# Tail of the MoE visit pipeline: shorter GpSimd and VectorE loops, a peeled last visit with its own result buffer, and interleaved last down-projection

A Trainium2 kernel in raw Bass, reviewed for correctness before it was run.

## The reference

~~~python
import jax, jax.numpy as jnp
from jax import lax
import numpy as np
D_MODEL = 1024
BATCH = 1
SEQ = 512
DEPTH = 1
D_MIX = D_MODEL
GDN_HEADS = 4
GDN_DK = 128
GDN_DV = 128
GDN_QK = GDN_HEADS * GDN_DK
GDN_V = GDN_HEADS * GDN_DV
GDN_CONV = 4
GDN_CHUNK = 64
CF_CH = D_MIX - GDN_V
CF_KERNEL = 31
N_EXPERTS = 32
TOP_K = 4
D_FF = D_MODEL
SWIGLU_LIMIT = 7.0
SWIGLU_ALPHA = 1.702
MOE_BLOCK = 128
NORM_EPS = 1e-6
OFF_Q = 0
OFF_K = OFF_Q + GDN_QK
OFF_V = OFF_K + GDN_QK
OFF_Z = OFF_V + GDN_V
OFF_B = OFF_Z + GDN_V
OFF_A = OFF_B + GDN_HEADS
OFF_CF = OFF_A + GDN_HEADS
IN_COLS = OFF_CF + 2 * CF_CH
kernel_name = "hybrid_gdn_conformer_moe_block"
def _rmsnorm(x, w):
    xf = x.astype(jnp.float32)
    y = xf * lax.rsqrt(jnp.mean(xf * xf, axis=-1, keepdims=True) + NORM_EPS)
    return (y * w.astype(jnp.float32)).astype(x.dtype)
def _layernorm(x, w, b):
    xf = x.astype(jnp.float32)
    mu = jnp.mean(xf, axis=-1, keepdims=True)
    xc = xf - mu
    y = xc * lax.rsqrt(jnp.mean(xc * xc, axis=-1, keepdims=True) + NORM_EPS)
    return (y * w.astype(jnp.float32) + b.astype(jnp.float32)).astype(x.dtype)
def _gated_rmsnorm(o, w, z):
    of = o.astype(jnp.float32)
    y = of * lax.rsqrt(jnp.mean(of * of, axis=-1, keepdims=True) + NORM_EPS) * w.astype(jnp.float32)
    return (y * jax.nn.silu(z.astype(jnp.float32))).astype(z.dtype)
def _l2norm(t):
    return t * lax.rsqrt(jnp.sum(t * t, axis=-1, keepdims=True) + NORM_EPS)
def _causal_dwconv(x, w):
    width, ch = w.shape
    return lax.conv_general_dilated(
        x, w[:, None, :].astype(x.dtype), window_strides=(1,), padding=[(width - 1, 0)],
        dimension_numbers=("NWC", "WIO", "NWC"), feature_group_count=ch)
def _chunked_gated_delta_rule(q, k, v, g, beta):
    f32 = jnp.float32
    b, s, h, dk = q.shape
    dv = v.shape[-1]
    c = GDN_CHUNK
    n = s // c
    q = q.astype(f32) * (dk ** -0.5)
    k, v, g, beta = k.astype(f32), v.astype(f32), g.astype(f32), beta.astype(f32)
    def chunks(t):
        return t.reshape(b, n, c, h, -1).transpose(0, 3, 1, 2, 4)
    q, k, v = chunks(q), chunks(k), chunks(v)
    g = g.reshape(b, n, c, h).transpose(0, 3, 1, 2)
    beta = beta.reshape(b, n, c, h).transpose(0, 3, 1, 2)
    g = jnp.cumsum(g, axis=-1)
    causal = jnp.tril(jnp.ones((c, c), dtype=bool))
    strict = jnp.tril(jnp.ones((c, c), dtype=bool), k=-1)
    diff = g[..., :, None] - g[..., None, :]
    decay = jnp.exp(jnp.where(causal, diff, -jnp.inf))
    kb = k * beta[..., None]
    vb = v * beta[..., None]
    a_strict = jnp.where(strict, jnp.einsum("bhncd,bhnmd->bhncm", kb, k) * decay, 0.0)
    lower = jnp.eye(c, dtype=f32) + a_strict
    rhs = jnp.concatenate([vb, kb * jnp.exp(g)[..., None]], axis=-1)
    sol = lax.linalg.triangular_solve(lower, rhs, left_side=True, lower=True, unit_diagonal=True)
    u_val = sol[..., :dv]
    w_key = sol[..., dv:]
    intra = jnp.einsum("bhncd,bhnmd->bhncm", q, k) * decay
    q_dec = q * jnp.exp(g)[..., None]
    k_tail = k * jnp.exp(g[..., -1:] - g)[..., None]
    g_tot = jnp.exp(g[..., -1])
    xs = tuple(jnp.moveaxis(t, 2, 0) for t in (u_val, w_key, q_dec, k_tail, intra, g_tot))
    def step(state, inp):
        u_c, w_c, qd_c, kt_c, in_c, gt_c = inp
        v_new = u_c - jnp.einsum("bhcd,bhde->bhce", w_c, state)
        o_c = jnp.einsum("bhcd,bhde->bhce", qd_c, state) + jnp.einsum("bhcm,bhme->bhce", in_c, v_new)
        state = state * gt_c[..., None, None] + jnp.einsum("bhcd,bhce->bhde", kt_c, v_new)
        return state, o_c
    state0 = jnp.zeros((b, h, dk, dv), f32)
    _, o = lax.scan(step, state0, xs)
    return o.transpose(1, 0, 3, 2, 4).reshape(b, s, h, dv)
def _moe(xn, w_router, b_router, w_gate_up, b_gate_up, w_down, b_down):
    b, s, d = xn.shape
    t = b * s
    xt = xn.reshape(t, d)
    logits = (xt @ w_router + b_router).astype(jnp.float32)
    top_val, top_idx = lax.top_k(logits, TOP_K)
    gates = jax.nn.softmax(top_val, axis=-1)
    p = t * TOP_K
    e_flat = top_idx.reshape(p).astype(jnp.int32)
    tok_flat = jnp.arange(p, dtype=jnp.int32) // TOP_K
    g_flat = gates.reshape(p)
    order = jnp.argsort(e_flat)
    e_s, tok_s, g_s = e_flat[order], tok_flat[order], g_flat[order]
    counts = jnp.bincount(e_s, length=N_EXPERTS).astype(jnp.int32)
    padded = ((counts + MOE_BLOCK - 1) // MOE_BLOCK) * MOE_BLOCK
    start = jnp.cumsum(counts) - counts
    pend = jnp.cumsum(padded)
    pstart = pend - padded
    dest = pstart[e_s] + (jnp.arange(p, dtype=jnp.int32) - start[e_s])
    n_blocks = -(-p // MOE_BLOCK) + N_EXPERTS
    rows = n_blocks * MOE_BLOCK
    row_tok = jnp.full((rows,), t, jnp.int32).at[dest].set(tok_s)
    row_gate = jnp.zeros((rows,), jnp.float32).at[dest].set(g_s)
    blk_start = jnp.arange(n_blocks, dtype=jnp.int32) * MOE_BLOCK
    blk_exp = jnp.minimum(jnp.searchsorted(pend, blk_start, side="right"), N_EXPERTS - 1)
    x_pad = jnp.concatenate([xt, jnp.zeros((1, d), xt.dtype)], axis=0)
    xb = x_pad[row_tok].reshape(n_blocks, MOE_BLOCK, d)
    def expert_block(args):
        x_blk, e = args
        hid = x_blk @ w_gate_up[e] + b_gate_up[e]
        gate, up = hid[:, :D_FF], hid[:, D_FF:]
        gate = jnp.minimum(gate, SWIGLU_LIMIT)
        up = jnp.clip(up, -SWIGLU_LIMIT, SWIGLU_LIMIT)
        glu = gate * jax.nn.sigmoid(SWIGLU_ALPHA * gate)
        return ((up + 1.0) * glu) @ w_down[e] + b_down[e]
    yb = lax.map(expert_block, (xb, blk_exp))
    weighted = yb.reshape(rows, d).astype(jnp.float32) * row_gate[:, None]
    y = jax.ops.segment_sum(weighted, row_tok, num_segments=t + 1)[:t]
    return y.astype(xn.dtype).reshape(b, s, d)
def setup_inputs(seed: int = 0) -> dict:
    key = jax.random.key(seed)
    ks = jax.random.split(key, 20)
    f32 = jnp.float32
    nrm = lambda k, shape, sc: jax.random.normal(k, shape, f32) * sc
    return {
        "x": jax.random.normal(ks[0], (BATCH, SEQ, D_MODEL), f32),
        "attn_norm_w": 1.0 + nrm(ks[1], (DEPTH, D_MODEL), 0.02),
        "w_in": nrm(ks[2], (DEPTH, D_MODEL, IN_COLS), D_MODEL ** -0.5),
        "gdn_conv_w": nrm(ks[3], (DEPTH, GDN_CONV, 2 * GDN_QK + GDN_V), GDN_CONV ** -0.5),
        "gdn_a_log": jnp.log(jax.random.uniform(ks[4], (DEPTH, GDN_HEADS), f32, 1.0, 16.0)),
        "gdn_dt_bias": nrm(ks[5], (DEPTH, GDN_HEADS), 0.1),
        "gdn_norm_w": 1.0 + nrm(ks[6], (DEPTH, GDN_DV), 0.02),
        "cf_dw_w": nrm(ks[7], (DEPTH, CF_KERNEL, CF_CH), CF_KERNEL ** -0.5),
        "cf_dw_b": nrm(ks[8], (DEPTH, CF_CH), 0.02),
        "cf_ln_w": 1.0 + nrm(ks[9], (DEPTH, CF_CH), 0.02),
        "cf_ln_b": nrm(ks[10], (DEPTH, CF_CH), 0.02),
        "w_out": nrm(ks[11], (DEPTH, D_MIX, D_MODEL), D_MIX ** -0.5),
        "ffn_norm_w": 1.0 + nrm(ks[12], (DEPTH, D_MODEL), 0.02),
        "w_router": nrm(ks[13], (DEPTH, D_MODEL, N_EXPERTS), D_MODEL ** -0.5),
        "b_router": nrm(ks[14], (DEPTH, N_EXPERTS), 0.01),
        "w_gate_up": nrm(ks[15], (DEPTH, N_EXPERTS, D_MODEL, 2 * D_FF), D_MODEL ** -0.5),
        "b_gate_up": nrm(ks[16], (DEPTH, N_EXPERTS, 2 * D_FF), 0.02),
        "w_down": nrm(ks[17], (DEPTH, N_EXPERTS, D_FF, D_MODEL), D_FF ** -0.5),
        "b_down": nrm(ks[18], (DEPTH, N_EXPERTS, D_MODEL), 0.02),
        "final_norm_w": 1.0 + nrm(ks[19], (D_MODEL,), 0.02),
    }
def reference(x, attn_norm_w, w_in, gdn_conv_w, gdn_a_log, gdn_dt_bias, gdn_norm_w,
              cf_dw_w, cf_dw_b, cf_ln_w, cf_ln_b, w_out, ffn_norm_w, w_router, b_router,
              w_gate_up, b_gate_up, w_down, b_down, final_norm_w):
    b, s, _ = x.shape
    for l in range(DEPTH):
        h = _rmsnorm(x, attn_norm_w[l])
        proj = h @ w_in[l]
        qkv = jax.nn.silu(_causal_dwconv(proj[..., OFF_Q:OFF_Z], gdn_conv_w[l]))
        q = _l2norm(qkv[..., :GDN_QK].astype(jnp.float32).reshape(b, s, GDN_HEADS, GDN_DK))
        k = _l2norm(qkv[..., GDN_QK:2 * GDN_QK].astype(jnp.float32).reshape(b, s, GDN_HEADS, GDN_DK))
        v = qkv[..., 2 * GDN_QK:].reshape(b, s, GDN_HEADS, GDN_DV)
        z = proj[..., OFF_Z:OFF_B].reshape(b, s, GDN_HEADS, GDN_DV)
        beta = jax.nn.sigmoid(proj[..., OFF_B:OFF_A].astype(jnp.float32))
        g = -jnp.exp(gdn_a_log[l].astype(jnp.float32)) * jax.nn.softplus(
            proj[..., OFF_A:OFF_CF].astype(jnp.float32) + gdn_dt_bias[l].astype(jnp.float32))
        o = _chunked_gated_delta_rule(q, k, v, g, beta)
        out_a = _gated_rmsnorm(o, gdn_norm_w[l], z).reshape(b, s, GDN_V)
        cf = proj[..., OFF_CF:]
        u = cf[..., :CF_CH] * jax.nn.sigmoid(cf[..., CF_CH:])
        u = _causal_dwconv(u, cf_dw_w[l]) + cf_dw_b[l]
        u = jax.nn.silu(_layernorm(u, cf_ln_w[l], cf_ln_b[l]))
        mix = jnp.concatenate([out_a.astype(x.dtype), u.astype(x.dtype)], axis=-1)
        x = x + mix @ w_out[l]
        x = x + _moe(_rmsnorm(x, ffn_norm_w[l]), w_router[l], b_router[l],
                     w_gate_up[l], b_gate_up[l], w_down[l], b_down[l])
    return _rmsnorm(x, final_norm_w)
_drawn_inputs = setup_inputs
def setup_inputs(seed=0):
    import zlib
    import numpy as np
    out = dict(_drawn_inputs(seed))
    spreads = {}
    factors = {'gdn_dt_bias': 4.383, 'b_gate_up': 5.714, 'b_down': 6.606, 'final_norm_w': 2.831}
    for name, (base, spread) in spreads.items():
        noise = np.random.default_rng([zlib.crc32(name.encode()), seed]).standard_normal(out[name].shape)
        drawn = base * np.exp(spread * noise) if base else spread * noise
        out[name] = __import__('jax').numpy.asarray(drawn.astype(out[name].dtype))
    for name, factor in factors.items():
        out[name] = (out[name] * factor).astype(out[name].dtype)
    return out
~~~

## The kernel before

This version passed the check below.

Parts that the change does not touch are left out, as marked.

~~~python
from contextlib import ExitStack
import concourse.bass as bass
from concourse import mybir
F32 = mybir.dt.float32
I32 = mybir.dt.int32
BF16 = mybir.dt.bfloat16
ALU = mybir.AluOpType
ACT = mybir.ActivationFunctionType
AX_X = mybir.AxisListType.X
P = 128
CHUNK = 64
TOP_K = 4
EPS = 1e-6
LIMIT = 7.0
ALPHA = 1.702
GROUP = 32
GROUPS = 4
CAP = GROUP * GROUPS
STAGES = 4
def block_kernel(nc, x, attn_norm_w, w_in, gdn_conv_w, gdn_a_log, gdn_dt_bias, gdn_norm_w, cf_dw_w, cf_dw_b,
                 cf_ln_w, cf_ln_b, w_out, ffn_norm_w, w_router, b_router, w_gate_up, b_gate_up, w_down,
                 b_down, final_norm_w, out):
    _, SEQ, D = x.shape
    H = gdn_a_log.shape[1]
    DK = gdn_norm_w.shape[1]
    QK = H * DK
    CF = cf_dw_w.shape[2]
    TAPS = cf_dw_w.shape[1]
    CONV = gdn_conv_w.shape[1]
    E = w_router.shape[2]
    T = SEQ // P
    KC = D // P
    CT = CF // P
    TH = T * H
    HALF = D // 2
    QD = D // 4
    PAD = TAPS - 1
    OFF_Z = 3 * QK
    OFF_BA = OFF_Z + QK
    OFF_CF = OFF_BA + 2 * H
    SLOT = 2 * D
    NR_ROWS = SEQ
    PAST = 4 * SEQ
    ROUNDS_MAX = -(-SEQ // CAP)
# ... lines 45 to 49 left out
    with ExitStack() as ctx:
        def sb(name, cols, dt=F32):
            return ctx.enter_context(nc.sbuf_tensor(name, [P, cols], dt))
        def sem(name):
            return ctx.enter_context(nc.semaphore(name))
# ... lines 55 to 118 left out
        LEVELS = [1, 2, 4, 8, 16, 32]
        lmask = {s: consts[:, (8 + i) * P:(9 + i) * P] for i, s in enumerate(LEVELS)}
        lmask1t = consts[:, 16 * P:17 * P]
        epst = consts[:, 14 * P:14 * P + 1]
# ... lines 123 to 136 left out
        PT = take(CT, 52)
# ... lines 138 to 149 left out
        pos = take(T, E)
        slot_gate = take(STAGES, GROUPS)
        rnd = take(8)
        rowf = take(GROUPS)
# ... lines 154 to 160 left out
        S = view(sqbuf, 0, H, P)
        vn = view(sqbuf, SEQ, H, P)
        osb = [view(dslots, CT * (SEQ + PAD) + CT * SEQ + i * SEQ, H, P) for i in range(2)]
        osq = view(dslots, CT * (SEQ + PAD) + CT * SEQ + 2 * SEQ, H, P)
        mixT = [view(dslots, CT * (SEQ + PAD) + CT * SEQ + (3 + i) * SEQ, H, P) for i in range(2)]
        normrow = view(dslots, CT * (SEQ + PAD) + CT * SEQ + 5 * SEQ, P)
        router = take(KC, E)
        assert off[0] <= 2048, off[0]
        lgT = vbuf[:, 0:P]
        GT = vbuf[0:E, :]
        bdn = intra[0:E, 0:D]
        ab_sb = thbuf[:, 0:SEQ]
        prow = qkbuf[0:52, 0:CF]
        xg = view(wq, 0, GROUPS, QD)
        xT = view(wq, CAP * 8, GROUPS, KC * GROUP)
        hidT = view(wq, CAP * 16, GROUPS, 2, KC * GROUP)
        sg = view(zrows, 0, GROUPS, KC * GROUP)
        u2 = view(zrows, CAP * 8, GROUPS, KC * GROUP)
        g2 = view(intra, 0, GROUPS, KC * GROUP)
        actT = view(intra, CAP * 8, GROUPS, KC * GROUP)
        yb = view(rows, 0, GROUPS, QD)
        finw = rows[:, D:2 * D]
        fin = view(hbuf, 0, T, D)
        bank = [ctx.enter_context(nc.psum_tensor(f"bank{i}", [P, 512], F32)) for i in range(8)]
        xn_dram = nc.dram_tensor("xn_rows", [NR_ROWS, D], F32, kind="Internal").ap()
        acc_dram = nc.dram_tensor("acc_rows", [NR_ROWS, D], F32, kind="Internal").ap()
        xn_q = xn_dram.rearrange("r (j n) -> (r j) n", j=4)
        acc_q = acc_dram.rearrange("r (j n) -> (r j) n", j=4)
        x_in = [sem(f"x_in{t}") for t in range(T)]
        xres_in = [sem(f"xres_in{t}") for t in range(T)]
        slot_in = [sem(f"slot_in{i}") for i in range(12)]
        param_in, gate_in, bias_in, late_in, wr_in = (sem(n) for n in
                                                      ("param_in", "gate_in", "bias_in", "late_in", "wr_in"))
        fin_in = [sem(f"fin_in{t}") for t in range(T)]
        acc_out, last_out = sem("acc_out"), sem("last_out")
        xn_out = [sem(f"xn_out{i}") for i in range(2)]
        act_self, dve_self, pool_self = sem("act_self"), sem("dve_self"), sem("pool_self")
        consts_ready, masks_ready = sem("consts_ready"), sem("masks_ready")
        params_turned, params_ready, bias_turned, bias_ready = (sem(n) for n in (
            "params_turned", "params_ready", "bias_turned", "bias_ready"))
# ... lines 201 to 229 left out
        gt_done, gt_copied, bd_done, acc_ready = (sem(n) for n in ("gt_done", "gt_copied", "bd_done", "acc_ready"))
        hot_ready, idx_done, idx_ready, gathered, xt_ready = (sem(n) for n in (
            "hot_ready", "idx_done", "idx_ready", "gathered", "xt_ready"))
        gu_used, hid_ready, g2_ready, sg_ready, act_ready = (sem(n) for n in (
            "gu_used", "hid_ready", "g2_ready", "sg_ready", "act_ready"))
        d_used, y_ready, scattered, y_last = sem("d_used"), sem("y_ready"), sem("scattered"), sem("y_last")
        d_last = [sem(f"d_last{g}") for g in range(GROUPS)]
        fss_ready, fin_ready, pool_step, landed = (sem(n) for n in ("fss_ready", "fin_ready", "pool_step",
                                                                    "landed"))
        router_ready, rows_known = sem("router_ready"), sem("rows_known")
        class Own:
# ... lines 241 to 247 left out
        TILES = [("cf", i // 2, i % 2) for i in range(2 * CT)]
        TILES += [("qkv", i // 3, i % 3) for i in range(3 * H)]
        TILES += [("z", t, 0) for t in range(T)]
        NT = len(TILES)
        Q0 = 2 * CT
        Z0 = Q0 + 3 * H
        CF_A, CF_B = OFF_CF, OFF_CF + CF
        UNITS = [CF_A, CF_B, CF_A + 256, CF_B + 256, 0, QK, 2 * QK, 256, QK + 256, 2 * QK + 256]
        UNIT_OF = {}
# ... lines 257 to 260 left out
        NU = len(UNITS) + 2
        LAST_TILE = {}
# ... lines 263 to 265 left out
        GDN_STEPS = 16
        LAST_ORDER = (0, 2, 3, 1)
        XX_STEPS = 2 * len(LEVELS) - 1
        PER_SLOT = [5, 5, 6]
# ... lines 270 to 283 left out
        PAIRS = [(bank[0], bank[1]), (bank[2], bank[7])]
        BIAS_PAIRS = [(bank[4], bank[5]), (bank[2], bank[3])]
        block = ctx.enter_context(nc.Block())
        @block.sync
        def _(sp):
# ... lines 289 to 296 left out
            for u in range(NU):
# ... lines 298 to 301 left out
                else:
                    c = 4 * (u - NU + 2)
                    src = win[:, c:c + 4, OFF_Z:OFF_Z + QK]
                sp.dma_start(unit_ap(u), src).then_inc(slot_in[u % 8], 16)
            for i in range(4):
                sp.wait_ge(proj_done, LAST_TILE[4 + i] + 1)
                sp.dma_start(view(ring, (4 + i) * SLOT, 2, D), wout[:, 2 * i:2 * i + 2, :]).then_inc(
                    slot_in[4 + i], 16)
            def gate_up(i, c):
                e = i % E
                src = w_gate_up[0, e].rearrange("(p c) n -> p c n", c=KC)[:, c, :]
                sp.dma_start(view(ring, c * SLOT, SLOT), src).then_inc(slot_in[c], 16)
            def down_rows(e, u):
                return w_down[0, e].rearrange("(p c) n -> p c n", c=KC)[:, 2 * u:2 * u + 2, :]
            def down(i, u):
                e = i % E
                sp.dma_start(view(dslots, u * SLOT, 2, D), down_rows(e, u)).then_inc(slot_in[8 + u], 16)
            sp.wait_ge(proj_done, NT)
            for t in range(T):
# ... lines 321 to 327 left out
            for u in range(4):
                if u == 2:
                    sp.wait_ge(gathered, 16 * GROUPS)
                down(0, u)
            sp.wait_ge(route_ready, 1)
# ... lines 333 to 343 left out
            for u in range(4):
                sp.wait_ge(gu_used, m * KC + (KC + 2 * u + 2))
                sp.dma_start(view(ring, u * SLOT, 2, D), down_rows(E - 1, u)).then_inc(slot_in[u], 16)
            sp.wait_ge(scattered, m * (16 * GROUPS) + 32 * GROUPS)
            sp.wait_ge(acc_out, 16 * T)
            for t in range(T):
# ... lines 350 to 355 left out
        def _(pool):
# ... lines 357 to 400 left out
            for j in range(4):
                a = GROUP * j
                own.settle()
                own.mark(nc.gpsimd.memset(past[a:a + GROUP, :], float(PAST + j)))
            own.settle()
            nc.gpsimd.memset(ubuf[:, :, 0:PAD], 0.0).then_inc(masks_ready, 1)
# ... lines 407 to 413 left out
            def mask_decays(h):
                bc = lambda m: m.rearrange("p (o c) -> p o c", o=1).to_broadcast([P, T, P])
                pool.wait_ge(dec_ready, 2 * h + 1)
                nc.gpsimd.tensor_tensor(Dm, Dm, bc(strict), ALU.mult).then_inc(dmask_ready, 1)
# ... lines 418 to 437 left out
            def split(t):
                g, r = Gm[:, t, :], Gr[:, t, :]
                part = lambda k: tgv[:, t, :, k:k + 1].rearrange("p e o -> p (e o)")
                pool.wait_ge(gm_ready, t + 1)
                own.mark(nc.gpsimd.tensor_copy(part(2), g))
# ... lines 443 to 450 left out
            for t in range(T):
                if t == T - 1:
                    split(t - 1)
                pool.wait_ge(xn_ready, t + 1)
                pool.dma_start(xn_dram[t * P:(t + 1) * P, :], xn[:, t % 2, :]).then_inc(xn_out[t % 2], 16)
                if 1 <= t < T - 1:
                    split(t - 1)
            split(T - 1)
            for i in range(2):
                pool.wait_ge(xn_out[i], 16 * T // 2)
            def fetch_rows(now, stage, copies):
                nc.gpsimd.tensor_copy(now[:, :], idx[:, bass.ds(stage * GROUPS, GROUPS)]).then_inc(rows_known, 1)
                pool.wait_ge(rows_known, copies)
                pool.sem_inc(pool_step, 1)
            def gather(g):
                pool.indirect_dma_start(out=xg[:, g, :], out_offset=None, in_=xn_q,
                                        in_offset=bass.IndirectOffsetOnAxis(ap=idx_in[:, g:g + 1], axis=0),
                                        bounds_check=PAST - 1, oob_is_err=False).then_inc(gathered, 16)
            def scatter(g):
                pool.indirect_dma_start(out=acc_q,
                                        out_offset=bass.IndirectOffsetOnAxis(ap=idx_out[:, g:g + 1], axis=0),
                                        in_=yb[:, g, :], in_offset=None, bounds_check=PAST - 1,
                                        oob_is_err=False, compute_op=ALU.add).then_inc(scattered, 16)
            def idle(k, done):
                pool.dma_start(spare[0:1, k * H:(k + 1) * H], gdn_dt_bias[0:1, :]).then_inc(done, 16)
            def full_or_idle(i, full, empty):
                tokens = tokens_left(pool, i)
                with pool.If(tokens > 2 * GROUP):
                    full(2)
                    with pool.If(tokens > 3 * GROUP):
                        full(3)
                    with pool.Else():
                        empty(3)
                with pool.Else():
                    empty(2)
                    empty(3)
            pool.wait_ge(idx_ready, 1)
            fetch_rows(idx_in, 0, 1)
            for g in range(GROUPS):
                gather(g)
            for t in range(T):
                pool.wait_ge(acc_ready, t + 1)
                pool.dma_start(acc_dram[t * P:(t + 1) * P, :], x2[:, t, :]).then_inc(acc_out, 16)
            pool.wait_ge(idx_ready, 2)
            pool.wait_ge(xt_ready, 1)
            fetch_rows(idx_in, 1, 2)
            for g in range(GROUPS):
                gather(g)
            pool.wait_ge(acc_out, 16 * T)
            pool.wait_ge(route_ready, 1)
            m = visits_less_two(pool)
            pool.sem_inc(landed, 1)
            pool.wait_ge(idx_ready, 3)
            pool.wait_ge(xt_ready, 2)
            fetch_rows(idx_in, 2, 3)
            for g in range(GROUPS):
                gather(g)
            with pool.Fori(1, m + 2) as i:
                pool.wait_ge(idx_ready, i + 3)
                pool.wait_ge(xt_ready, i + 2)
                pool.sem_inc(pool_step, 1)
                fetch_rows(idx_in, (i + 2) % STAGES, i * 2 + 2)
                for g in range(2):
                    gather(g)
                full_or_idle(i + 2, gather, lambda g: idle(g - 2, gathered))
                pool.wait_ge(y_ready, i + 1)
                pool.sem_inc(pool_step, 1)
                fetch_rows(idx_out, (i - 1) % STAGES, i * 2 + 3)
                for g in range(2):
                    scatter(g)
                full_or_idle(i - 1, scatter, lambda g: idle(g, scattered))
                pool.wait_ge(scattered, i * (16 * GROUPS))
                pool.sem_inc(landed, 1)
            fetch_rows(idx_out, (E - 1) % STAGES, m * 2 + 6)
            for n, g in enumerate(LAST_ORDER):
                pool.wait_ge(y_last, n + 1)
                pool.sem_inc(pool_step, 1)
                scatter(g)
            pool.wait_ge(gathered, m * (16 * GROUPS) + 64 * GROUPS)
            pool.wait_ge(scattered, m * (16 * GROUPS) + 32 * GROUPS)
        @block.scalar
        def _(act):
            own = Own(act, act_self)
            A = nc.scalar.activation
            act.preload_act_table_set("natural_log_exp_and_others")
            act.dma_start(prow[0:TAPS, :], cf_dw_w[0]).then_inc(param_in, 16)
            act.dma_start(wab, win[:, :, OFF_BA:OFF_BA + 2 * H]).then_inc(gate_in, 16)
            act.dma_start(dtb, gdn_dt_bias[0:1, :].to_broadcast([P, H])).then_inc(gate_in, 16)
            act.dma_start(nA, gdn_a_log[0:1, :].to_broadcast([P, H])).then_inc(gate_in, 16)
            act.wait_ge(consts_ready, 1)
            for t in range(T):
                act.wait_ge(x_in[t], 16)
                own.mark(A(zrows[:, (t % 2) * D:(t % 2) * D + D], xr[:, t, :], ACT.Square,
                           accum_out=ssx[:, t:t + 1]))
                own.settle()
                own.mark(A(rstdx[:, t:t + 1], ssx[:, t:t + 1], ACT.Ln, bias=epst, scale=1.0 / D))
                own.settle()
# ... lines 548 to 553 left out
            for c in range(0, KC, 2):
                act.wait_ge(x_turned, c + 1)
                A(hT[:, c, :], bank[c][:, :], ACT.Copy, scale=PT[:, c % CT, 46 + c // CT:47 + c // CT]
                  ).then_inc(h_act, 1)
            act.wait_ge(ab_done, 1)
            A(ab_sb, bank[3][:, :], ACT.Copy).then_inc(ab_copied, 1)
            act.wait_ge(ab_turned, 1)
            act.wait_ge(gate_in, 48)
# ... lines 562 to 573 left out
            def tile_copy(s):
# ... lines 575 to 583 left out
                elif kind == "qkv":
                    i = 3 * a + b
                    act.wait_ge(proj_done, s + 1)
                    if i >= 2:
                        act.wait_ge(conv_ready, i - 1)
                    A(preb[i % 2][:, CONV - 1:], bank_of(s)[:, :], ACT.Copy).then_inc(proj_act, 1)
                else:
                    act.wait_ge(proj_done, s + 1)
# ... lines 592 to 617 left out
            def gdn(h, k):
# ... lines 619 to 627 left out
                if k == GDN_STEPS - 1:
                    act.wait_ge(uw_done, h + 1)
                    A(uval[:, h, :, :], view(bank[3], 0, T, P), ACT.Copy).then_inc(uw_ready, 1)
                    w = view(bank[4], 0, T, 2, CHUNK)
                    d = wqT[:, h, :, :].rearrange("p (t f) c -> p t f c", f=2)
                    A(d[:, :, 0, 0:CHUNK], w[:, :, 0, :], ACT.Copy).then_inc(uw_ready, 1)
                    A(d[:, :, 1, CHUNK:P], w[:, :, 1, :], ACT.Copy).then_inc(uw_ready, 1)
            for s in range(NT + 1):
                h, steps = gdn_of(s)
# ... lines 637 to 645 left out
                if s == 5:
                    act.wait_ge(bias_turned, 1)
                    A(bgu.rearrange("p a b -> p (a b)"), bank[5][:, :], ACT.Copy).then_inc(bias_ready, 1)
            act.wait_ge(a_ready, H)
            act.dma_start(normrow, gdn_norm_w[0:1, :].to_broadcast([P, P])).then_inc(late_in, 16)
# ... lines 651 to 658 left out
            def o_copy(n):
# ... lines 660 to 664 left out
                A(osb[t % 2][b:b + CHUNK, :, :], view(bank[3 + n % 2], 0, H, P)[ob:ob + CHUNK, :, :],
                  ACT.Copy).then_inc(o_copied, 1)
            def o_rstd(t):
                act.wait_ge(oss_ready, t + 1)
# ... lines 669 to 673 left out
            def mixT_copy(t):
                act.wait_ge(mix_turned, t + 1)
                if t >= 2:
                    act.wait_ge(op_done, t - 1)
                A(mixT[t % 2], view(bank[6], 0, H, P), ACT.Copy).then_inc(mixT_ready, 1)
            def x2_square(t):
                act.wait_ge(x2_ready, t + 1)
# ... lines 681 to 694 left out
            def lgT_copy(t):
                act.wait_ge(lgT_done, t + 1)
                if t >= 1:
                    act.wait_ge(lg_done, t)
                A(lgT, bank[5][:, 0:P], ACT.Copy).then_inc(lgT_copied, 1)
            def top_exp(t):
                act.wait_ge(mx_ready, t + 1)
# ... lines 702 to 745 left out
            act.wait_ge(gt_done, 1)
            A(GT, bank[7][0:E, :], ACT.Copy).then_inc(gt_copied, 1)
            act.wait_ge(route_ready, 1)
            m = visits_less_two(act)
            def results(stage):
                gates = slot_gate.rearrange("p s g -> p (s g)")
                for g in range(GROUPS):
                    ins = A(yb[:, g, :], bank[4 + g // 2][:, (g % 2) * QD:(g % 2 + 1) * QD], ACT.Copy,
                            scale=gates[:, bass.ds(stage * GROUPS + g, 1)])
                ins.then_inc(y_ready, 1)
            def sigmoid_gate(visit):
                act.wait_ge(g2_ready, visit)
                A(sg, g2, ACT.Sigmoid, scale=ALPHA).then_inc(sg_ready, 1)
            act.sem_inc(y_ready, 1)
            sigmoid_gate(1)
            with act.Fori(1, m + 2) as i:
                sigmoid_gate(i + 1)
                act.wait_ge(d_used, i * 4 + 4)
                act.wait_ge(landed, i)
                results((i - 1) % STAGES)
            act.wait_ge(landed, m + 2)
            for g in LAST_ORDER:
                act.wait_ge(d_last[g], 1)
                A(yb[:, g, :], bank[g][:, 0:QD], ACT.Copy,
                  scale=slot_gate[:, (E - 1) % STAGES, g:g + 1]).then_inc(y_last, 1)
            act.dma_start(finw, final_norm_w.rearrange("(o d) -> o d", o=1).to_broadcast([P, D])).then_inc(
                late_in, 16)
            act.preload_act_table_set("natural_log_exp_and_others")
            for t in range(T):
                act.wait_ge(fin_in[t], 16)
                A(zrows[:, (t % 2) * D:(t % 2 + 1) * D], fin[:, t, :], ACT.Square, accum_out=ssx[:, t:t + 1]
                  ).then_inc(fss_ready, 1)
                act.wait_ge(fss_ready, 3 * t + 1)
                A(ssx[:, t:t + 1], ssx[:, t:t + 1], ACT.Ln, bias=epst, scale=1.0 / D).then_inc(fss_ready, 1)
                act.wait_ge(fss_ready, 3 * t + 2)
                A(rstdx[:, t:t + 1], ssx[:, t:t + 1], ACT.Exp, scale=-0.5).then_inc(fss_ready, 1)
        @block.vector
        def _(dve):
            own = Own(dve, dve_self)
            V = nc.vector
            bcm = lambda m: m.rearrange("p (o c) -> p o c", o=1).to_broadcast([P, T, P])
            dve.wait_ge(consts_ready, 1)
            V.tensor_reduce(fold, ident.rearrange("p (j k) -> p k j", j=4)[:, 0:2 * H, :], AX_X, ALU.add
# ... lines 789 to 791 left out
            own.settle()
            own.mark(V.tensor_scalar(PT[:, :, 0:TAPS], PT[:, :, 0:TAPS], 0.5, None, ALU.mult))
            own.mark(V.tensor_scalar(PT[:, :, 32:34], PT[:, :, 32:34], 0.5, None, ALU.mult))
            own.settle()
            dve.sem_inc(params_ready, 1)
            for t in range(T):
                dve.wait_ge(rstdx_ready, t + 1)
                V.tensor_scalar(xr[:, t, :], xr[:, t, :], rstdx[:, t:t + 1], None, ALU.mult).then_inc(xs_ready, 1)
            for c in range(1, KC, 2):
                dve.wait_ge(x_turned, c + 1)
                V.tensor_scalar(hT[:, c, :], bank[c][:, :], PT[:, c % CT, 46 + c // CT:47 + c // CT], None,
                                ALU.mult).then_inc(h_dve, 1)
            dve.wait_ge(ab_turned, 1)
# ... lines 805 to 811 left out
            own.mark(V.tensor_scalar(beta, thb, 0.5, 0.5, ALU.mult, ALU.add))
            own.mark(V.tensor_scalar(ym, ym, 0.0, None, ALU.max))
            own.settle()
            own.mark(V.tensor_scalar(betah, beta, 0.5, None, ALU.mult))
            dve.wait_ge(ab_act, 2)
            own.mark(V.tensor_tensor(ym, ym, yl, ALU.add))
# ... lines 818 to 825 left out
            own.settle()
            dve.sem_inc(gc_ready, 1)
            dve.wait_ge(ab_act, 3)
            V.tensor_tensor(ge, beta, eg, ALU.mult).then_inc(ga_ready, 1)
# ... lines 830 to 895 left out
            def level(h, s):
                dve.wait_ge(p_done, 5 * h + LEVELS.index(s))
                V.tensor_tensor(Pm, view(bank[5], 0, T, P), bcm(lmask[s]), ALU.mult).then_inc(p_ready, 1)
            def level_x(h, s):
# ... lines 900 to 905 left out
            def gdn(h, k):
                if k == 0:
# ... lines 908 to 914 left out
                    dve.wait_ge(diff_ready, 2 * h + 1)
                    V.tensor_scalar(DT, DT, 0.0, None, ALU.min).then_inc(diff_ready, 1)
                if k == 1:
                    dve.wait_ge(egb_ready, h + 1)
# ... lines 919 to 1149 left out
            def xt_turn(visit):
                dve.wait_ge(gathered, visit * (16 * GROUPS))
                V.transpose(xT.rearrange("p g (c s) -> p g c s", c=KC),
                            xg.rearrange("p g (r c) -> p g c r", c=KC)).then_inc(xt_ready, 1)
            gates = slot_gate.rearrange("p s g -> p (s g)")
            STEPS_IDX = 3
            def numbers(base, stage):
                ps = bank[6][:, 0:GROUPS * 5].rearrange("p (g c) -> p g c", c=5)
                s = own.s
# ... lines 1159 to 1185 left out
            for r in range(ROUNDS_MAX):
                own.settle()
                own.mark(V.tensor_scalar(leftf, cnt, float(-r * CAP), 0.0, ALU.add, ALU.max))
                own.settle()
                own.mark(V.tensor_copy(left[:, r * E:(r + 1) * E], leftf))
            own.mark(V.memset(left[:, ROUNDS_MAX * E:], 0))
            own.settle()
            dve.sem_inc(route_ready, 1)
            hot(1)
            dve.wait_ge(hot_ready, 2 * T + 1)
# ... lines 1196 to 1203 left out
            dve.wait_ge(idx_done, 2)
            numbers(own.n, 1)
            own.n += STEPS_IDX
            hot(2)
# ... lines 1208 to 1210 left out
            dve.wait_ge(idx_done, 3)
            numbers(own.n, 2)
            own.n += STEPS_IDX
            hot(3)
            dve.wait_ge(hot_ready, 4 * T + 3)
            lower(3)
            def hid_turn(visit):
                dve.wait_ge(gu_used, visit * KC)
                for g in range(GROUPS):
                    V.transpose(hidT[:, g, :, :].rearrange("p h (c s) -> p h c s", c=KC),
                                bank[g][:, :].rearrange("p (h r c) -> p h c r", h=2, c=KC)).then_inc(hid_ready, 1)
            def act_part(e, visit, base):
                s = own.s
                c = base
                dve.wait_ge(hid_ready, visit * GROUPS)
                def biased(out, half):
                    bias = bgu[:, half * KC:(half + 1) * KC, bass.ds(e, 1)]
                    bias = bias.rearrange("p b o -> p (b o)").rearrange("p (b o) -> p b o", o=1)
                    for g in range(GROUPS):
                        V.tensor_tensor(out[:, g, :].rearrange("p (b s) -> p b s", b=KC),
                                        hidT[:, g, half, :].rearrange("p (b s) -> p b s", b=KC),
                                        bias.to_broadcast([P, KC, GROUP]), ALU.add).then_inc(s, 1)
                biased(g2, 0)
                c = c + GROUPS
                dve.wait_ge(s, c)
                V.tensor_scalar(g2, g2, LIMIT, None, ALU.min).then_inc(g2_ready, 1)
                biased(u2, 1)
                c = c + GROUPS
                dve.wait_ge(s, c)
                V.tensor_scalar(u2, u2, LIMIT, -LIMIT, ALU.min, ALU.max).then_inc(s, 1)
                c = c + 1
                dve.wait_ge(sg_ready, visit)
                V.tensor_tensor(g2, g2, sg, ALU.mult).then_inc(s, 1)
                c = c + 1
                dve.wait_ge(s, c)
                dve.wait_ge(d_used, visit * 4)
                flat = lambda v: v.rearrange("p g n -> p (g n)")
                V.scalar_tensor_tensor(out=flat(actT), in0=flat(u2), scalar=1.0, in1=flat(g2), op0=ALU.add,
                                       op1=ALU.mult).then_inc(act_ready, 1)
            STEPS_ACT = 2 * GROUPS + 2
            LOOP_OWN = STEPS_IDX + STEPS_ACT
            hid_turn(1)
            xt_turn(2)
            act_part(0, 1, own.n)
            own.n += STEPS_ACT
            with dve.Fori(1, m + 2) as i:
                base = (i - 1) * LOOP_OWN + own.n
                dve.wait_ge(idx_done, i + 3)
                dve.wait_ge(rows_known, i * 2 + 1)
                numbers(base, (i + 2) % STAGES)
                e3 = (i + 3) % E
                hot(e3)
                dve.wait_ge(hot_ready, (i + 4) * (T + 1) - 1)
                lower(e3)
                hid_turn(i + 1)
                xt_turn(i + 2)
                act_part(i % E, i + 1, base + STEPS_IDX)
            dve.wait_ge(late_in, 32)
            for t in range(T):
                dve.wait_ge(fss_ready, 3 * t + 3)
                V.scalar_tensor_tensor(out=fin[:, t, :], in0=fin[:, t, :], scalar=rstdx[:, t:t + 1], in1=finw,
                                       op0=ALU.mult, op1=ALU.mult).then_inc(fin_ready, 1)
        @block.tensor
        def _(pe):
            M = nc.tensor.matmul
            TR = nc.tensor.transpose
            pe.wait_ge(consts_ready, 1)
            pe.wait_ge(param_in, 112)
            for j in range(CT):
                ins = TR(view(bank[3], 0, CT, 64)[:, j, 0:50], prow[0:50, j * P:(j + 1) * P], ident[0:50, 0:50])
            ins.then_inc(params_turned, 1)
            for t in range(T):
                pe.wait_ge(xs_ready, t + 1)
                if t == 0:
                    pe.wait_ge(params_ready, 1)
                for c in range(KC):
# ... lines 1287 to 1292 left out
            for r in range(2):
                for j in range(4):
                    c = 4 * r + j
                    ins = M(bank[3][GROUP * j:GROUP * j + 2 * H, :], wab[:, c, :], hT[:, c, :], start=(r == 0),
                            stop=(r == 1), skip_group_check=True)
            ins.then_inc(ab_done, 1)
# ... lines 1299 to 1332 left out
            def proj(s, c):
# ... lines 1334 to 1336 left out
                if kind == "z":
                    u = NU - 2 + c // 4
                    pe.wait_ge(slot_in[u % 8], 32)
                    ins = M(bank_of(s)[:, :], hT[:, c, a * P:(a + 1) * P], unit_ap(u)[:, c % 4, :],
                            start=(c == 0), stop=(c == KC - 1))
                else:
                    u, half = UNIT_OF[s]
                    pe.wait_ge(slot_in[u % 8], 16 * (u // 8 + 1))
                    ins = M(bank_of(s)[:, :], unit_ap(u)[:, c, half * P:(half + 1) * P], hT[:, c, :],
                            start=(c == 0), stop=(c == KC - 1))
# ... lines 1347 to 1419 left out
            AT = {0: (1, 3, 5, 7, 8), 5: (2, 4, 5, 7, 8), 10: (1, 2, 4, 5, 7, 8)}
# ... lines 1421 to 1483 left out
            def outp(t, k0, k1):
                pair = PAIRS[t % 2]
                for k in range(k0, k1):
# ... lines 1487 to 1490 left out
                    if k == 0 and t == 0:
                        pe.wait_ge(cmix_ready, CT)
                        pe.wait_ge(crs_ready, 1)
                        for i in range(4):
                            pe.wait_ge(slot_in[4 + i], 32)
                    if c == 0 and half == 0:
                        pe.wait_ge(mixT_ready, t + 1)
# ... lines 1498 to 1620 left out
            m = visits_less_two(pe)
            pe.sem_inc(d_used, 4)
            def gu_mm(c, g):
                w = view(ring, c * SLOT, 2, D)
                for j in range(4):
                    ins = M(bank[g][GROUP * j:GROUP * (j + 1), :], xT[:, g, c * GROUP:(c + 1) * GROUP],
                            w[:, :, j * QD:(j + 1) * QD], start=(c == 0), stop=(c == KC - 1))
                return ins
            def gate_up(i, first=False):
                tokens = tokens_left(pe, i)
                for c0 in range(0, KC, 2):
                    pe.wait_ge(slot_in[c0], i * 16 + 48)
                    pe.wait_ge(slot_in[c0 + 1], i * 16 + 48)
                    with pe.If(tokens > 2 * GROUP):
                        for c in (c0, c0 + 1):
                            gu_mm(c, 2)
                        with pe.If(tokens > 3 * GROUP):
                            for c in (c0, c0 + 1):
                                gu_mm(c, 3)
# ... lines 1640 to 1652 left out
            def down_mm(u, g):
                w = view(dslots, u * SLOT, 2, D)
                for cc in range(2):
                    c = 2 * u + cc
                    for j in range(4):
                        b, col = bank[4 + g // 2], (g % 2) * QD
                        ins = M(b[GROUP * j:GROUP * (j + 1), col:col + QD],
                                actT[:, g, c * GROUP:(c + 1) * GROUP],
                                w[:, cc, j * QD:(j + 1) * QD],
                                start=(c == 0 and g % 2 == 0), stop=(c == KC - 1),
                                skip_group_check=True)
                return ins
            def down(i, tokens):
                for u in range(4):
                    pe.wait_ge(slot_in[8 + u], i * 16 + 16)
                    with pe.If(tokens > 2 * GROUP):
                        down_mm(u, 2)
                        with pe.If(tokens > 3 * GROUP):
                            down_mm(u, 3)
                    down_mm(u, 0)
                    down_mm(u, 1).then_inc(d_used, 1)
            pe.wait_ge(xt_ready, 1)
            pe.wait_ge(acc_ready, T)
            gate_up(0, first=True)
            with pe.Fori(1, m + 2) as i:
                pe.wait_ge(hid_ready, i * GROUPS)
                pe.wait_ge(xt_ready, i + 1)
                gate_up(i)
                pe.wait_ge(act_ready, i)
                pe.wait_ge(y_ready, i)
                tokens = tokens_left(pe, i - 1)
                down(i - 1, tokens)
            pe.wait_ge(act_ready, m + 2)
            pe.wait_ge(y_ready, m + 2)
            tokens = tokens_left(pe, m + 1)
            for u in range(4):
                pe.wait_ge(slot_in[u], m * 16 + 80)
            def last_down(g):
                for c in range(KC):
                    w = view(ring, (c // 2) * SLOT, 2, D)[:, c % 2, :]
                    for j in range(4):
                        ins = M(bank[g][GROUP * j:GROUP * (j + 1), 0:QD],
                                actT[:, g, c * GROUP:(c + 1) * GROUP],
                                w[:, j * QD:(j + 1) * QD], start=(c == 0), stop=(c == KC - 1))
                ins.then_inc(d_last[g], 1)
            last_down(0)
            with pe.If(tokens > 2 * GROUP):
                last_down(2)
                with pe.If(tokens > 3 * GROUP):
                    last_down(3)
                with pe.Else():
                    pe.sem_inc(d_last[3], 1)
            with pe.Else():
                pe.sem_inc(d_last[2], 1)
                pe.sem_inc(d_last[3], 1)
            last_down(1)
_INS = ['x', 'attn_norm_w', 'w_in', 'gdn_conv_w', 'gdn_a_log', 'gdn_dt_bias', 'gdn_norm_w', 'cf_dw_w', 'cf_dw_b',
        'cf_ln_w', 'cf_ln_b', 'w_out', 'ffn_norm_w', 'w_router', 'b_router', 'w_gate_up', 'b_gate_up', 'w_down',
        'b_down', 'final_norm_w']
def kernel(**inputs):
    import numpy as _np
    import concourse.bacc as _bacc
    from concourse import mybir as _mybir
    from concourse.bass_utils import run_bass_kernel_spmd as _run
    nc = _bacc.Bacc("TRN2", target_bir_lowering=False, num_devices=1)
    arrays, args = {}, []
    for name in _INS:
        a = _np.ascontiguousarray(inputs[name])
        arrays[f"in_{name}_dram"] = a
        args.append(nc.dram_tensor(f"in_{name}_dram", a.shape, _mybir.dt.from_np(a.dtype), kind="ExternalInput").ap())
    shape = tuple(inputs['x'].shape)
    args.append(nc.dram_tensor("out_0_dram", shape, _mybir.dt.float32, kind="ExternalOutput").ap())
    block_kernel(nc, *args)
    r = _run(nc, [arrays], core_ids=[0])
    return r.results[0]["out_0_dram"]
~~~

## The change

The change shortens the end of the expert loop. GpSimd and VectorE no longer run a full extra trip of index, gather and transpose work for visits past the end, and the last visit's results go to a separate buffer `y_end` so that ScalarE need not wait for the previous scatter. TensorE takes the last down-projection slot by slot as its weights arrive. GpSimd fetches the output row numbers before it waits for the results, and skips scatters for groups that hold no tokens.

~~~diff
--- before.py
+++ after.py
@@ -178,8 +178,9 @@
         u2 = view(zrows, CAP * 8, GROUPS, KC * GROUP)
         g2 = view(intra, 0, GROUPS, KC * GROUP)
         actT = view(intra, CAP * 8, GROUPS, KC * GROUP)
         yb = view(rows, 0, GROUPS, QD)
+        y_end = view(wq, CAP * 16, GROUPS, QD)
         finw = rows[:, D:2 * D]
         fin = view(hbuf, 0, T, D)
         bank = [ctx.enter_context(nc.psum_tensor(f"bank{i}", [P, 512], F32)) for i in range(8)]
         xn_dram = nc.dram_tensor("xn_rows", [NR_ROWS, D], F32, kind="Internal").ap()
@@ -465,12 +466,12 @@
             def gather(g):
                 pool.indirect_dma_start(out=xg[:, g, :], out_offset=None, in_=xn_q,
                                         in_offset=bass.IndirectOffsetOnAxis(ap=idx_in[:, g:g + 1], axis=0),
                                         bounds_check=PAST - 1, oob_is_err=False).then_inc(gathered, 16)
-            def scatter(g):
+            def scatter(g, numbers=idx_out, y=yb):
                 pool.indirect_dma_start(out=acc_q,
-                                        out_offset=bass.IndirectOffsetOnAxis(ap=idx_out[:, g:g + 1], axis=0),
-                                        in_=yb[:, g, :], in_offset=None, bounds_check=PAST - 1,
+                                        out_offset=bass.IndirectOffsetOnAxis(ap=numbers[:, g:g + 1], axis=0),
+                                        in_=y[:, g, :], in_offset=None, bounds_check=PAST - 1,
                                         oob_is_err=False, compute_op=ALU.add).then_inc(scattered, 16)
             def idle(k, done):
                 pool.dma_start(spare[0:1, k * H:(k + 1) * H], gdn_dt_bias[0:1, :]).then_inc(done, 16)
             def full_or_idle(i, full, empty):
@@ -504,30 +505,39 @@
             pool.wait_ge(xt_ready, 2)
             fetch_rows(idx_in, 2, 3)
             for g in range(GROUPS):
                 gather(g)
-            with pool.Fori(1, m + 2) as i:
+            with pool.Fori(1, m + 1) as i:
                 pool.wait_ge(idx_ready, i + 3)
                 pool.wait_ge(xt_ready, i + 2)
                 pool.sem_inc(pool_step, 1)
                 fetch_rows(idx_in, (i + 2) % STAGES, i * 2 + 2)
                 for g in range(2):
                     gather(g)
                 full_or_idle(i + 2, gather, lambda g: idle(g - 2, gathered))
+                fetch_rows(idx_out, (i - 1) % STAGES, i * 2 + 3)
                 pool.wait_ge(y_ready, i + 1)
                 pool.sem_inc(pool_step, 1)
-                fetch_rows(idx_out, (i - 1) % STAGES, i * 2 + 3)
                 for g in range(2):
                     scatter(g)
                 full_or_idle(i - 1, scatter, lambda g: idle(g, scattered))
                 pool.wait_ge(scattered, i * (16 * GROUPS))
                 pool.sem_inc(landed, 1)
-            fetch_rows(idx_out, (E - 1) % STAGES, m * 2 + 6)
-            for n, g in enumerate(LAST_ORDER):
-                pool.wait_ge(y_last, n + 1)
+            fetch_rows(idx_out, (E - 2) % STAGES, m * 2 + 4)
+            pool.wait_ge(gathered, m * (16 * GROUPS) + 48 * GROUPS)
+            fetch_rows(idx_in, (E - 1) % STAGES, m * 2 + 5)
+            pool.wait_ge(y_ready, m + 2)
+            pool.sem_inc(pool_step, 1)
+            for g in range(2):
+                scatter(g)
+            full_or_idle(m, scatter, lambda g: idle(g, scattered))
+            def last_scatter(g):
+                pool.wait_ge(y_last, LAST_ORDER.index(g) + 1)
                 pool.sem_inc(pool_step, 1)
-                scatter(g)
-            pool.wait_ge(gathered, m * (16 * GROUPS) + 64 * GROUPS)
+                scatter(g, idx_in, y_end)
+            last_scatter(0)
+            full_or_idle(m + 1, last_scatter, lambda g: idle(g, scattered))
+            last_scatter(1)
             pool.wait_ge(scattered, m * (16 * GROUPS) + 32 * GROUPS)
         @block.scalar
         def _(act):
             own = Own(act, act_self)
@@ -762,12 +772,11 @@
                 sigmoid_gate(i + 1)
                 act.wait_ge(d_used, i * 4 + 4)
                 act.wait_ge(landed, i)
                 results((i - 1) % STAGES)
-            act.wait_ge(landed, m + 2)
             for g in LAST_ORDER:
                 act.wait_ge(d_last[g], 1)
-                A(yb[:, g, :], bank[g][:, 0:QD], ACT.Copy,
+                A(y_end[:, g, :], bank[g][:, 0:QD], ACT.Copy,
                   scale=slot_gate[:, (E - 1) % STAGES, g:g + 1]).then_inc(y_last, 1)
             act.dma_start(finw, final_norm_w.rearrange("(o d) -> o d", o=1).to_broadcast([P, D])).then_inc(
                 late_in, 16)
             act.preload_act_table_set("natural_log_exp_and_others")
@@ -1252,9 +1261,9 @@
             hid_turn(1)
             xt_turn(2)
             act_part(0, 1, own.n)
             own.n += STEPS_ACT
-            with dve.Fori(1, m + 2) as i:
+            with dve.Fori(1, m + 1) as i:
                 base = (i - 1) * LOOP_OWN + own.n
                 dve.wait_ge(idx_done, i + 3)
                 dve.wait_ge(rows_known, i * 2 + 1)
                 numbers(base, (i + 2) % STAGES)
@@ -1264,8 +1273,10 @@
                 lower(e3)
                 hid_turn(i + 1)
                 xt_turn(i + 2)
                 act_part(i % E, i + 1, base + STEPS_IDX)
+            hid_turn(m + 2)
+            act_part(E - 1, m + 2, m * LOOP_OWN + own.n)
             dve.wait_ge(late_in, 32)
             for t in range(T):
                 dve.wait_ge(fss_ready, 3 * t + 3)
                 V.scalar_tensor_tensor(out=fin[:, t, :], in0=fin[:, t, :], scalar=rstdx[:, t:t + 1], in1=finw,
@@ -1684,29 +1695,38 @@
                 down(i - 1, tokens)
             pe.wait_ge(act_ready, m + 2)
             pe.wait_ge(y_ready, m + 2)
             tokens = tokens_left(pe, m + 1)
-            for u in range(4):
-                pe.wait_ge(slot_in[u], m * 16 + 80)
-            def last_down(g):
-                for c in range(KC):
-                    w = view(ring, (c // 2) * SLOT, 2, D)[:, c % 2, :]
+            def last_down(u, g):
+                w = view(ring, u * SLOT, 2, D)
+                for cc in range(2):
+                    c = 2 * u + cc
                     for j in range(4):
                         ins = M(bank[g][GROUP * j:GROUP * (j + 1), 0:QD],
                                 actT[:, g, c * GROUP:(c + 1) * GROUP],
-                                w[:, j * QD:(j + 1) * QD], start=(c == 0), stop=(c == KC - 1))
-                ins.then_inc(d_last[g], 1)
-            last_down(0)
+                                w[:, cc, j * QD:(j + 1) * QD], start=(c == 0), stop=(c == KC - 1))
+                if u == 3:
+                    ins.then_inc(d_last[g], 1)
+            for u in range(3):
+                pe.wait_ge(slot_in[u], m * 16 + 80)
+                last_down(u, 0)
+                last_down(u, 1)
+                with pe.If(tokens > 2 * GROUP):
+                    last_down(u, 2)
+                    with pe.If(tokens > 3 * GROUP):
+                        last_down(u, 3)
+            pe.wait_ge(slot_in[3], m * 16 + 80)
+            last_down(3, 0)
             with pe.If(tokens > 2 * GROUP):
-                last_down(2)
+                last_down(3, 2)
                 with pe.If(tokens > 3 * GROUP):
-                    last_down(3)
+                    last_down(3, 3)
                 with pe.Else():
                     pe.sem_inc(d_last[3], 1)
             with pe.Else():
                 pe.sem_inc(d_last[2], 1)
                 pe.sem_inc(d_last[3], 1)
-            last_down(1)
+            last_down(3, 1)
 _INS = ['x', 'attn_norm_w', 'w_in', 'gdn_conv_w', 'gdn_a_log', 'gdn_dt_bias', 'gdn_norm_w', 'cf_dw_w', 'cf_dw_b',
         'cf_ln_w', 'cf_ln_b', 'w_out', 'ffn_norm_w', 'w_router', 'b_router', 'w_gate_up', 'b_gate_up', 'w_down',
         'b_down', 'final_norm_w']
 def kernel(**inputs):
~~~

## The check

The check is the build for the chip, then a run in the instruction-level simulator with its race detector on. The run must end, and the outputs must be finite and agree with the reference within bounds. The ways it can end:

A. it passes
B. a data race: two accesses to the same memory (SBUF, PSUM or DRAM) that nothing orders, a PSUM bank conflict among them
C. a semaphore race: a wait that different increments can meet, or an increment or clear that is not ordered with a wait and can change what the wait sees
D. deadlock or hang: instructions wait on each other for ever, whether the build finds the cycle, the simulator stops, or the run times out
E. NaN or inf turns up in an output or on the way
F. wrong values: finite, but they differ from the reference by more than the check allows
G. a read of memory that was never written or still holds another tile's data, or an access out of bounds
H. the build refuses the kernel: no space, an operand or instruction that the hardware rules do not allow, or a check of the builder such as low-precision accumulation
I. the chip stops the program with an error

## The review, before the run

Visits are 0 to m+1. The GpSimd and VectorE loops now run i = 1..m; the ScalarE and TensorE loops still run i = 1..m+1.

**Counts**
- `gathered`: 3·64 before the loop plus 64m equals `m * (16 * GROUPS) + 48 * GROUPS`. Safe.
- `rows_known`: 2m+3 after the loop, then 2m+4 and 2m+5. Safe.
- `landed` reaches m+1, which is ScalarE's last loop wait. `y_ready` reaches m+2.
- `scattered` totals 64(m+2), idles included.
- `y_last`: `LAST_ORDER.index(g) + 1` gives 1, 4, 2, 3 for groups 0, 1, 2, 3. Safe.
- VectorE's peeled `act_part` has base `m * LOOP_OWN + own.n`, which is right with no `numbers` step. `d_used` reaches 4m+8 as needed.
- TensorE trip m+1 needs `hid_ready` 4(m+1) and `xt_ready` m+2, both from VectorE trip m. Its index matmul is not shown. If `gate_up(i)` handles visit i+2, which `first=True` suggests, `hot` of visit m+3 exists. If it handles visit i+3, it hangs.

**Buffers of the tail**
- `y_end` lies over the first half of `hidT`. ScalarE writes it after `d_last`, which follows `act_ready` m+2, so the `hidT` reads are over. Safe.
- `idx_in` is reused only after the full `gathered` wait. `idx_out` is reused after the loop's `scattered` wait. Safe.
- `finw` and `yb` are disjoint. Stages (E-2)%4 and (E-1)%4 match visits m and m+1.
- The interleaved `last_down` keeps one accumulation group per bank and quadrant, with `start` only at c = 0. Safe.

**Least trusted: the moved `fetch_rows(idx_out, (i - 1) % STAGES, i * 2 + 3)`**

VectorE trip j waits `rows_known, i * 2 + 1` and then runs `numbers(base, (i + 2) % STAGES)`. That refills both `idx` and `slot_gate` for stage (j+2)%4. The write to `slot_gate` is inferred from the `gates` view defined just before `numbers`. The stage last belonged to visit j-2. Its gates are read by ScalarE in trip j-1, as `scale=gates[...]` in `results`, which ends by raising `y_ready` to j.

Count 2j+1 is GpSimd's `idx_out` copy of trip j-1. Before, that copy stood after `pool.wait_ge(y_ready, i + 1)`, which is y_ready ≥ j. One semaphore therefore protected both the row numbers and the gates. Now the copy comes first, and GpSimd's newest `y_ready` knowledge is j-1, which covers only visit j-3.

Other paths do not restore the order:
- `idx_done` j+3 comes from `gate_up`, ahead of TensorE's `y_ready` wait of trip j. TensorE has then seen only y_ready ≥ j-1.
- `sg_ready` j is raised before `results` of visit j-2.
- `d_used` 4j lets ScalarE begin that read but does not say it ended.

With j = 2, VectorE writes stage 0 for visit 4 while nothing orders ScalarE's read of stage 0 for visit 0. This is an unordered write after read in SBUF, repeated every trip.

**Second place: visits m and m+1 scatter with no `scattered` wait between them**

The loop had `pool.wait_ge(scattered, i * (16 * GROUPS))`. The tail goes from `full_or_idle(m, ...)` to `last_scatter(0)` with no such wait, and ScalarE's `landed, m + 2` wait is gone too.
- A token routed to both experts of the tail names the same `acc_q` row in two accumulating DMAs. About six tokens would do so for experts 30 and 31 under even routing. The Trainium skill's DMA page says that accumulates in flight on the same bytes lose additions, and that one queue does not order them.
- If both visits have at most 96 tokens, both issue `idle(3, scattered)`. These are two unordered writes of the same `spare` bytes.

Both are further data races. If the detector overlooked them, the accumulate could become wrong values.

**Numerics:** unused groups still multiply old finite bank data by their gates. Their results are no longer scattered, so no new NaN source appears.

Chances: A 5%, B 82%, C 2%, D 5%, E 1%, F 3%, G 1%, H 1%, I 0%.

Forecast: B

## The result

The version failed with a data race.

~~~text
RaceCondition: Single-core race (core 0)
WRITE(small) without proper synchronization with prior op READ(small) which is Activation instruction #172, but this WRITE is only synchronized with Activation instructions through #171.
Prior Instruction I-1188 : ACT Activation out=[dt.float32@rows_set:[[4096, 128], [1, 256]]] in=[dt.float32@bank4_set:[[512, 128], [1, 256]], 0, dt.float32@small_set:R[Activation_tmp_1186][[2048, 128], [1, 1]], 0] func=ActivationFunctionType.Copy 
Current Instruction I-2358 : DVE TensorReduce out=[dt.float32@small_set:R[DVE_tmp_2369][[2048, 128], [1, 4]]] in=[dt.float32@bank6_set+2:[[512, 128], [5, 4], [1, 3]]] op=AluOpType.add axis=AxisListType.X  update:S[dve_self]++1
~~~

## The repair

A later version passed the same check. Against the failing version:

~~~diff
--- before.py
+++ after.py
@@ -508,38 +508,41 @@
                 gather(g)
             with pool.Fori(1, m + 1) as i:
                 pool.wait_ge(idx_ready, i + 3)
                 pool.wait_ge(xt_ready, i + 2)
                 pool.sem_inc(pool_step, 1)
                 fetch_rows(idx_in, (i + 2) % STAGES, i * 2 + 2)
                 for g in range(2):
                     gather(g)
                 full_or_idle(i + 2, gather, lambda g: idle(g - 2, gathered))
-                fetch_rows(idx_out, (i - 1) % STAGES, i * 2 + 3)
                 pool.wait_ge(y_ready, i + 1)
                 pool.sem_inc(pool_step, 1)
+                fetch_rows(idx_out, (i - 1) % STAGES, i * 2 + 3)
                 for g in range(2):
                     scatter(g)
                 full_or_idle(i - 1, scatter, lambda g: idle(g, scattered))
                 pool.wait_ge(scattered, i * (16 * GROUPS))
                 pool.sem_inc(landed, 1)
             fetch_rows(idx_out, (E - 2) % STAGES, m * 2 + 4)
             pool.wait_ge(gathered, m * (16 * GROUPS) + 48 * GROUPS)
+            pool.sem_inc(pool_step, 1)
             fetch_rows(idx_in, (E - 1) % STAGES, m * 2 + 5)
             pool.wait_ge(y_ready, m + 2)
             pool.sem_inc(pool_step, 1)
             for g in range(2):
                 scatter(g)
             full_or_idle(m, scatter, lambda g: idle(g, scattered))
             def last_scatter(g):
                 pool.wait_ge(y_last, LAST_ORDER.index(g) + 1)
                 pool.sem_inc(pool_step, 1)
                 scatter(g, idx_in, y_end)
+            pool.wait_ge(scattered, m * (16 * GROUPS) + 16 * GROUPS)
+            pool.sem_inc(pool_step, 1)
             last_scatter(0)
             full_or_idle(m + 1, last_scatter, lambda g: idle(g, scattered))
             last_scatter(1)
             pool.wait_ge(scattered, m * (16 * GROUPS) + 32 * GROUPS)
         @block.scalar
         def _(act):
             own = Own(act, act_self)
             A = nc.scalar.activation
             act.preload_act_table_set("natural_log_exp_and_others")
~~~

## Which parts matter

Each of these was run through the same check:

- only the part of the repair at lines 517 to 520 (from `fetch_rows(idx_out, (i - 1) % STAGES, i * 2 + 3)`) of the failing version: failed with a data race ("RaceCondition: Single-core race (core 0) / READ(acc_rows) without proper synchronization with prior op WRITE(acc_rows) that updates scattered to 1936, but this READ only waited on scattered >= 1920. Both are SDMA packets (numbered per (queue, engine) ring, over the whole run, in the order their producers registered them): prior is packet #260 on SWDGE queue 0 (qPoolDynamic) engine 1; current is packet #264 on SWDGE queue 0 (qPoolDynamic) engine 0: different SDMA engines of one queue, and nothing but a waited semaphore orders packets across engines. Remed")
- only the part of the repair at lines 527 to 527 (from `fetch_rows(idx_in, (E - 1) % STAGES, m * 2 + 5)`) of the failing version: failed with a data race, as before
- only the part of the repair at lines 537 to 537 (from `last_scatter(0)`) of the failing version: failed with a data race, as before
- the repair without its part at lines 517 to 520 (from `fetch_rows(idx_out, (i - 1) % STAGES, i * 2 + 3)`) of the failing version: failed with a data race, as before
- the repair without its part at lines 527 to 527 (from `fetch_rows(idx_in, (E - 1) % STAGES, m * 2 + 5)`) of the failing version: passed the check
- the repair without its part at lines 537 to 537 (from `last_scatter(0)`) of the failing version: failed with a data race ("RaceCondition: Single-core race (core 0) / READ(acc_rows) without proper synchronization with prior op WRITE(acc_rows) that updates scattered to 1936, but this READ only waited on scattered >= 1920. Both are SDMA packets (numbered per (queue, engine) ring, over the whole run, in the order their producers registered them): prior is packet #260 on SWDGE queue 0 (qPoolDynamic) engine 1; current is packet #264 on SWDGE queue 0 (qPoolDynamic) engine 0: different SDMA engines of one queue, and nothing but a waited semaphore orders packets across engines. Remed")

## Why

The fault the tool stopped on is the new place of one line in the GpSimd loop. `fetch_rows(idx_out, (i - 1) % STAGES, i * 2 + 3)` now stands before `pool.wait_ge(y_ready, i + 1)`.

**What the order carried before.** VectorE in trip j waits `dve.wait_ge(rows_known, i * 2 + 1)`, then runs `numbers(base, (i + 2) % STAGES)`. Count 2j+1 is GpSimd's `idx_out` copy of trip j-1, since 2(j-1)+3 = 2j+1. Stage (j+2) % 4 is the stage of visit j-2. ScalarE reads that visit's gates in trip j-1, through `scale=gates[:, bass.ds(stage * GROUPS + g, 1)]`. `y_ready` starts at 1 through `act.sem_inc`, so trip j-1 raises it to j.

In the version before, the copy that made `rows_known` 2j+1 came after GpSimd had seen `y_ready` ≥ j. So VectorE's wait also covered the gate reads.

**What the change broke.** GpSimd now makes that copy having seen only `y_ready` ≥ j-1. VectorE may then write stage 0 for visit 4 in trip 2 while ScalarE still has to read stage 0 for visit 0.

**The message.** It shows this pair.
- The prior op is a Copy from bank4, offset 0, into `rows`, with a pointer scale in `small`: the g = 0 copy of `results`.
- The current op is a VectorE reduction from bank6 into four columns of `small`. The body of `numbers` is left out above, but `ps` has the same stride of 5.
- "Only synchronized ... through #171" fits too. The last activation before the g = 0 copy is the Sigmoid, and `act_part` waits for it on `sg_ready`.

**A second fault lay behind it.** The tail scatters visits m and m+1 with no `scattered` wait between them, and both accumulate into `acc_q`. With only the first part of the repair, the tool reports a read of `acc_rows` that waited on 1920, against a write that raises the count to 1936. The loop's last wait is 64m, so 1920 gives m = 30. Then 1936 is the first completion of the tail's visit-m scatters.

**The repair.**
- Lines 517 to 520 put the copy back after the `y_ready` wait. Without this part the first race remains; with this part alone it is gone. It is a cure: GpSimd cannot issue the copy until the gate reads are done.
- Line 537 adds `pool.wait_ge(scattered, m * (16 * GROUPS) + 16 * GROUPS)`, that is 1984, before `last_scatter(0)`. Without this part the `acc_rows` race appears. It too is a cure: visit m's accumulates have landed before visit m+1's are issued.
- Line 527, the added `pool.sem_inc(pool_step, 1)`, was not needed against either fault. The repair without it passes, and that part alone leaves the first race.

The first and third parts are both needed, and together they pass the check.

**Not settled.** No run isolates the two `idle(3, scattered)` writes to `spare`, which the new `scattered` wait would order as well. The lines that raise `idx_done` are left out, so how close the first race comes in time is not shown.

## On a chip

Both faults can do harm on a chip, though no chip run is shown. In the first, a late ScalarE copy would scale one visit's results by another visit's gates; this rests on the code and on the Trainium skill's "Trainium Architecture — The Big Picture", which says the engines run in parallel and are ordered only by semaphores. In the second, additions to a shared token row can be lost, as the Trainium skill's "DMA: Bandwidth & Descriptors" reports from trn2 for accumulates in flight on the same bytes.

## The review in hindsight

The review was right in the letter, the line and the mechanism. The step that decided it was asking what the `rows_known` wait protected besides the row numbers: "One semaphore therefore protected both the row numbers and the gates." It mapped count 2j+1 to GpSimd's copy of trip j-1 and stage (j+2)%4 to visit j-2, then compared `y_ready` before and after the move.

It also went through the other paths that might have restored the order. Its line "`sg_ready` j is raised before `results` of visit j-2" is the gap the tool reports, with VectorE synchronized up to the instruction just before the gate read. Its inference that `numbers` writes `slot_gate`, made without seeing the body, agrees with the message.

The second place it named, tail scatters of visits m and m+1 with no `scattered` wait between them, was confirmed by the run with only the first part of the repair. The overlapping `idle` writes to `spare` were never reported by a run. The runs show no real flaw in the review.

## What to carry to other kernels

When an instruction that signals a semaphore is moved ahead of a wait, list everything its waiters touch afterwards: the signal may have carried the moved-over wait's order to a buffer the instruction itself never uses. When a loop's last trip is peeled into a tail, check that each end-of-trip wait still stands between the peeled parts, above all between accumulating DMAs that can name the same rows. A checker that stops at the first race can hide a second, so the whole change should be traced again after the first repair.
